# A change to a kernel

A Trainium2 kernel in raw Bass. Each change is traced through the code before it is run; then its result is given, and at the end why.

## The inputs

From the reference program:

~~~python
D_MODEL = 1024
BATCH = 1
SEQ = 512
DEPTH = 2
D_MLSTM = D_MODEL
N_MLSTM_HEADS = 4
MLSTM_HEAD_DIM = D_MLSTM // N_MLSTM_HEADS
D_CONV = D_MODEL
N_CONV_GROUPS = 8
D_MIX = D_MLSTM + D_CONV
D_IN_PROJ = 2 * D_MLSTM + 2 * D_CONV
MLSTM_CONV_K = 4
CONFORMER_CONV_K = 31
CHUNK = 128
D_FF = 4 * D_MODEL
N_ADA = 6
EPS = 1e-6
DEPTH_2 = 1
HEAD_DIM = 64
A_HEADS = 8
A_KV_HEADS = 2
IDX_HEADS = 8
IDX_DIM = 64
TOPK_MAX = 256
B_HEADS = 8
B_KV_HEADS = 2
WINDOW = 128
Q_BLOCK = 128
D_FF_2 = 4 * D_MODEL
ROPE_THETA = 10000.0
RMS_EPS = 1e-6
LN_EPS = 1e-6
A_Q = A_HEADS * HEAD_DIM
A_KV = A_KV_HEADS * HEAD_DIM
IDX_Q = IDX_HEADS * IDX_DIM
B_Q = B_HEADS * HEAD_DIM
B_KV = B_KV_HEADS * HEAD_DIM
SPLIT_SIZES = (A_Q, A_KV, A_KV, IDX_Q, IDX_DIM, IDX_HEADS, B_Q, B_KV, B_KV, D_MODEL, D_MODEL)
D_IN = sum(SPLIT_SIZES)
_drawn_inputs = setup_inputs
def setup_inputs(seed=0):
    out = dict(first_inputs(seed))
    for name, value in second_inputs(seed + 1).items():
        if name != "x":
            out[name + "_2"] = value
    return out
def setup_inputs(seed=0):
    import zlib
    import numpy as np
    out = dict(_drawn_inputs(seed))
    spreads = {}
    factors = {'b_conv_m': 4.332,
     'g_mh': 3.299,
     'b_dw': 3.629,
     'b_cn': 6.398,
     'attn_norm_w_2': 5.682,
     'idx_k_norm_w_2': 8.0,
     'idx_k_norm_b_2': 8.0,
     'sinks_2': 33.28,
     'mlp_norm_w_2': 3.331,
     'final_norm_w_2': 8.011}
    for name, (base, spread) in spreads.items():
        noise = np.random.default_rng([zlib.crc32(name.encode()), seed]).standard_normal(out[name].shape)
        drawn = base * np.exp(spread * noise) if base else spread * noise
        out[name] = __import__('jax').numpy.asarray(drawn.astype(out[name].dtype))
    for name, factor in factors.items():
        out[name] = (out[name] * factor).astype(out[name].dtype)
    return out
~~~

## The kernel

This version passes the check below. Parts that the changes do not touch are left out, as marked.

~~~python
from contextlib import ExitStack
import numpy as np
import concourse.bass as bass
from concourse import mybir
ALU = mybir.AluOpType
ACT = mybir.ActivationFunctionType
F32 = mybir.dt.float32
F32R = mybir.dt.float32r
P = 128
T = 512
D = 1024
NT = D // P
LAYERS = 2
HEADS = 4
BLK = T // P
FF = 4
EPS = 1e-6
MOST = 1e18
DVE_GROUP = 21
NEG = -1e30
CONV_M, CONV_C = 4, 31
CHAINED = 6
SHARED = 6
SHARES = NT - SHARED
TAP_TILE = 2
TAPS = (CONV_C - 1) * SHARES
TAPS_FROM = 11
RING = 4
KC = 4
CW = 256
AHEAD = 3
EARLY = 6
I_GLU, I_XM, I_V, I_Q, I_K, I_GATE, I_Z, I_OUT, I_FF = 0, 16, 24, 26, 28, 30, 32, 40, 56
FF_CHUNKS = 16
LAYER_CHUNKS = I_FF + FF * FF_CHUNKS
GATE_CHUNKS = (I_GATE, I_GATE + 1)
O_GLU, O_XM, O_V, O_Q, O_K, O_VT, O_Z, O_HEAD, O_OUTH, O_FF = 0, 16, 24, 32, 40, 48, 56, 64, 80, 88
FF_TILES = 16
# ... lines 39 to 44 stand in the diff
class Signal:
    def __init__(self, sem, layer=0, group=0):
        self.sem, self.layer, self.group = sem, layer, group
class Place:
    def __init__(self, layer=0, group=None):
        self.layer, self.group = layer, group
    def value(self, signal, n):
        v = n
        if signal.layer:
            v = self.layer * signal.layer + v
        if signal.group and self.group is not None:
            v = self.group * signal.group + v
        return v
class Steps:
    def __init__(self, eng, sem):
        self.eng, self.sem, self.n, self.loops, self.began = eng, sem, 0, [], []
    def did(self, instruction):
        instruction.then_inc(self.sem, 1)
        self.n += 1
        return self.n
    def wait(self, n=None):
        v = self.n if n is None else n
        for register, per in self.loops:
            v = register * per + v
        self.eng.wait_ge(self.sem, v)
    def enter(self, register, per):
        self.loops.append((register, per))
        self.began.append(self.n)
    def leave(self, times):
        _, per = self.loops.pop()
        start = self.began.pop()
        assert self.n - start == per, (self.eng, self.n - start, per)
        self.n = start + per * times
class Region:
    def __init__(self, tensors, starts):
        self.tensors, self.starts = tensors, starts
    def __getitem__(self, at):
        rows, columns = at
        k = max(k for k in range(len(self.tensors)) if self.starts[k] <= columns.start)
        start = self.starts[k]
# ... lines 85 to 90 left out
class Plan:
# ... lines 92 to 96 left out
    def chunk(self, tiles, finished=()):
        for at, n in finished:
            self.tile[n] = self.used[-1] + at + 1
        self.used.append(self.used[-1] + tiles)
# ... lines 101 to 108 left out
    def token_group(self, n):
# ... lines 110 to 112 left out
        for h in range(2):
            for c in range(NT // 2 - 1):
                self.chunk(2)
            self.used.append(self.used[-1] + 2)
# ... lines 117 to 171 left out
for _o in ROPED:
    ROPE_SUMS.append((ROPE_SUMS[-1] if ROPE_SUMS else 0) + (4 if _o in (U_AK, U_BK) else 1))
# ... lines 174 to 203 left out
def program(nc, w, out):
    ctx = ExitStack()
    with ctx:
# ... lines 207 to 215 left out
        SA, SB_, SC, SD = 0, SLOT, 2 * SLOT, 3 * SLOT
        SE = SD + NT * AROW
        SF = SE + NT * XROW + ROWS_ROOM
        SG, SH = SF + SLOT, SF + 2 * SLOT
# ... lines 220 to 222 left out
        for k, (start, end) in enumerate(zip(starts, starts[1:])):
            with nc.sbuf_tensor(f"slot{k}_f", [P, end - start], F32) as slot_f:
                slots_f.append(slot_f)
            slots_r.append(sb(f"slot{k}_r", [P, end - start], F32R))
# ... lines 227 to 248 left out
        ada_acc = sb("ada_acc", [P, T])
        scale = sb("scale", [P, 4 * NT])
        shift = sb("shift", [P, 2 * NT])
        cact = sb("cact", [P, NT])
# ... lines 253 to 265 left out
        gate_pick = ident_sums[:]
        PB = [ps(f"product{i}") for i in range(4)]
        PM = [ps(f"side{i}") for i in range(4)]
# ... lines 269 to 279 left out
        def ada_raw(slot, b):
            return region_f[:, slot + b * 4 * T:slot + (b + 1) * 4 * T].rearrange("p (k c) -> p k c", k=4)
        FIRST_RAW = [SG, SC, SD, SE, SG, SF, SG, SF]
        vtok = region_f[:, SF:SF + BLK * D].rearrange("p (s c) -> p s c", s=BLK)
        first_rows = [ada_acc[:], sqt[:, 0, :]]
        def first_columns(k):
            return PM[1][:, 4 * k:4 * k + 4]
        max_row = ada_acc[0:HEADS, :]
# ... lines 288 to 291 left out
        one_row = ones[0:HEADS, 0:1].to_broadcast([HEADS, T])
# ... lines 293 to 340 left out
        first_loaded = [Signal(sem(f"first_ada_loaded{k}")) for k in range(ADA_GLU)]
# ... lines 342 to 347 left out
        ada_used = Signal(sem("ada_used"), 0, ADA_GROUP)
        ada_summed = Signal(sem("ada_summed"), 0, ADA_GROUP)
        ada_cols = Signal(sem("ada_columns"), 0, ADA_GROUP)
# ... lines 351 to 459 left out
        dve_sem = sem("vector_steps")
# ... lines 461 to 488 left out
        def wait(eng, place, signal, n):
            eng.wait_ge(signal.sem, place.value(signal, n))
# ... lines 491 to 507 left out
        def _(sp):
# ... lines 509 to 511 left out
            def load(plan, i, src, dst=None):
# ... lines 513 to 515 left out
                sp.dma_start(slot if dst is None else dst(slot), src).then_inc(loaded[chunk_slot(i)].sem, 16)
# ... lines 517 to 526 left out
            def load_ada(layer, columns, k, slot=SG, halves=(0, 1)):
                for b in halves:
                    wait(sp, place, (ada_used, ada_summed)[b], k + 1)
                    settled(sp)
                    src = w["w_ada"][layer, b * 4 * P:(b + 1) * 4 * P, columns]
                    sp.dma_start(ada_raw(slot, b), rows_of(src)).then_inc(ada_loaded[b].sem, 16)
# ... lines 533 to 553 left out
            def load_first(unit):
                for b in range(2):
                    src = w["w_ada"][0, b * 4 * P:(b + 1) * 4 * P, unit_cols(unit)]
                    sp.dma_start(ada_raw(FIRST_RAW[unit], b), rows_of(src)).then_inc(first_loaded[unit].sem, 16)
# ... lines 558 to 560 left out
            def load_params(l):
# ... lines 562 to 564 left out
                def param(dst, src):
                    sp.dma_start(dst, src).then_inc(params_loaded.sem, 16)
# ... lines 567 to 574 left out
            for l in range(LAYERS):
# ... lines 576 to 586 left out
                def whole_unit(k, freed_by=None):
                    if l == 0:
                        if freed_by is not None:
                            wait(sp, place, ada_summed, freed_by + 2)
# ... lines 591 to 675 left out
        def _(pool):
# ... lines 677 to 694 left out
            pool.sem_inc(ada_used.sem, 1)
            pool.sem_inc(ada_summed.sem, 1)
# ... lines 697 to 791 left out
        def _(act):
            steps = Steps(act, act_sem)
            def high_part(place, plan, i):
# ... lines 795 to 799 left out
                act.activation(whole(ring_high[:, s, :, :], n), whole(ring_f[:, s, :, :], n),
                               ACT.Copy).then_inc(high_ready.sem, 1)
# ... lines 802 to 835 left out
            def split_high(place, n, ahead, move=None, value=lambda t: va[:, t % 2, :], begin=None):
                for t in range(NT):
# ... lines 838 to 844 left out
                    else:
                        ins = act.activation(tile_r(SA, t), value(t), ACT.Copy)
# ... lines 847 to 864 left out
            def hidden_high(place, o0, t):
                wait_taken(act, place, o0 + t)
                act.activation(tile_r(SC, t), va[:, t % 2, :], ACT.Copy).then_inc(fh_ready.sem, 1)
            def conv_high(place, t):
                wait(act, place, ca_ready, t + 1)
                act.activation(tile_r(SD, t), tile(SC, t), ACT.Copy).then_inc(cah_ready.sem, 1)
# ... lines 871 to 878 left out
                def make(self, place, n):
                    for u in range(self.made, min(self.made + n, TAPS)):
                        k, t = 1 + u // SHARES, TAP_TILE + u % SHARES
                        if u >= 4:
                            wait(act, place, tap_used, u - 3)
                        at = V_WDW + k * NT + t
                        act.activation(tap[u % 4], gated(t, k, T), ACT.Identity,
                                       scale=cols[:, at:at + 1]).then_inc(tap_ready.sem, 1)
                    self.made = min(self.made + n, TAPS)
            act.wait_ge(consts.sem, 1)
            act.wait_ge(c_cols.sem, 1)
            act.activation(cact[:], PM[0][:, 0:NT], ACT.Silu).then_inc(c_act.sem, 1)
            act.wait_ge(x_loaded.sem, 16 * BLK)
            for s in range(BLK):
                ins = act.activation(region_f[:, SF + s * D:SF + (s + 1) * D], x_rows[:, s, :], ACT.Square,
                                     accum_out=x_sums[:, s:s + 1])
            steps.did(ins)
            square_root_next()
            deviation(Place(), x_sums, D, root_ready)
            def first_rows_out(k):
                wait(act, Place(), ada_used, k + 2)
                if k >= 2:
                    wait(act, Place(), ada_cols, k - 1)
                act.activation(first_rows[k % 2], PM[0 if k % 2 == 0 else 3][:], ACT.Copy).then_inc(ada_summed.sem, 1)
            for l in range(LAYERS):
                place = Place(l)
                cols = param_cols[l]
                ahead = Ahead(LAYER, AHEAD if l else 0)
                if l == 0:
                    for k in range(2):
                        first_rows_out(k)
                        ahead.upto(place, k + 1)
                if l:
                    split_high(place, 0, ahead, lambda t: shift[:, t:t + 1], passing)
                else:
                    def last_rows_out():
                        first_rows_out(2)
                        first_rows_out(3)
                    split_high(place, 0, ahead, lambda t: shift[:, t:t + 1], begin=last_rows_out)
                taps = Taps()
# ... lines 919 to 924 stand in the diff
                            taps.make(place, 2)
                        wait_done(act, place, LAYER, o_glub(t))
                        act.activation(tile(SC, t), bank(o_glub(t))[:], ACT.Sigmoid).then_inc(taken[o_glub(t) % 4].sem, 1)
                    if p > 1:
                        taps.make(place, 2)
                    ahead.of(place, I_GLU + 4 * p + 2)
                    if p > 1:
                        taps.make(place, 2)
                    ahead.of(place, I_GLU + 4 * p + 3)
                    if p > 1:
                        taps.make(place, 2)
                def silu_short(t):
                    wait(act, place, c4_ready, t + 1)
                    act.activation(tile(SF, t), tile(SF, t), ACT.Silu,
                                   bias=cols[:, V_BCM + t:V_BCM + t + 1]).then_inc(xc_ready.sem, 1)
                wait(act, place, ada_summed, 1 + (ADA_GLU if l == 0 else 2 * ADA_UNITS))
                for t in range(NT):
                    o = O_XM + t
                    ahead.of(place, I_XM + t)
                    if t % 2 == 0:
                        taps.make(place, 2)
                    wait_done(act, place, LAYER, o)
                    steps.did(act.activation(xm(t, CONV_M - 1, T), bank(o)[:], ACT.Copy))
                    steps.wait()
                    act.activation(tile_r(SG, t), bank(o)[:], ACT.Copy).then_inc(xmh_ready.sem, 1)
                    if t % 2:
                        taps.make(place, 2)
                    if t >= 3:
                        silu_short(t - 3)
                for hd in range(HEADS):
                    taps.make(place, 1)
                    for t in (2 * hd, 2 * hd + 1):
                        o = O_V + t
                        ahead.of(place, I_V + hd // 2)
                        if 5 + t < NT:
                            silu_short(5 + t)
                        wait_done(act, place, LAYER, o)
                        wait_taken(act, place, O_XM + t)
                        act.activation(xm(t, CONV_M - 1, T), bank(o)[:], ACT.Copy).then_inc(taken[o % 4].sem, 1)
                    for t in (2 * hd, 2 * hd + 1):
                        wait(act, place, xc_ready, t + 1)
                        act.activation(tile_r(SG, t), tile(SF, t), ACT.Copy).then_inc(xch_ready.sem, 1)
                for t in range(NT):
# ... lines 968 to 970 left out
                    act.activation(tile(SH, t), bank(o)[:], ACT.Copy).then_inc(taken[o % 4].sem, 1)
                    if t % 2:
                        taps.make(place, 1)
                for hd in range(HEADS):
                    ahead.of(place, I_K + hd // 2)
                    wait_done(act, place, LAYER, O_K + 2 * hd + 1)
                    for t in (2 * hd, 2 * hd + 1):
                        o = O_K + t
                        act.activation(tile(SG, t), bank(o)[:], ACT.Copy).then_inc(taken[o % 4].sem, 1)
                    taps.make(place, 2)
                for j in range(8):
# ... lines 982 to 985 left out
                    for half, signal in ((0, vhalf_ready), (1, taken[o % 4])):
                        hd = 2 * (j % 2) + half
                        at = j // 2 * HEADS + hd
                        act.activation(vtok[:, j // 2, hd * 2 * P:(hd + 1) * 2 * P], bank(o)[:, half * 2 * P:(half + 1) * 2 * P],
                                       ACT.Copy, accum_out=v_sums[:, at:at + 1]).then_inc(signal.sem, 1)
# ... lines 991 to 1003 left out
                for t in range(NT):
# ... lines 1005 to 1007 left out
                    if t == 2:
                        wait(act, place, acol_done, 1)
                        act.activation(a_cols, PM[1][:, 0:BLK * HEADS], ACT.Copy).then_inc(acol_ready.sem, 1)
# ... lines 1011 to 1029 left out
                def conv_share(t):
                    o = o_outa(t)
                    wait_done(act, place, LAYER, o)
                    act.activation(tile(SA, t), bank(o)[:], ACT.Copy).then_inc(taken[o % 4].sem, 1)
# ... lines 1034 to 1076 left out
                def head_out_high(t):
                    wait(act, place, hy_ready, t + 1)
                    act.activation(tile_r(SF, t), va[:, t % 2, :], ACT.Copy).then_inc(hyh_ready.sem, 1)
# ... lines 1080 to 1092 left out
                mlp_group(Place(l, FF - 1), LAYER, Ahead(LAYER, I_FF + EARLY), I_FF, O_FF,
                          lambda *found: output_stats(place, 1, SE, lambda t: scale[:, 3 * NT + t:3 * NT + t + 1], *found))
# ... lines 1095 to 1097 left out
            def swap(src, dst, signal, quadrants=4):
                for q in range(quadrants):
                    p0, p1 = q * 32, (q ^ 1) * 32
                    act.activation(dst[p0:p0 + 32, :], src[p1:p1 + 32, :], ACT.Copy).then_inc(signal.sem, 1)
# ... lines 1102 to 1112 left out
            act.activation(ik_raw, bank(U_IK)[0:IK, :], ACT.Copy).then_inc(taken[U_IK % 4].sem, 1)
# ... lines 1114 to 1126 left out
            def token_values(k, o):
                ahead.of(place, CHUNK_OF[PAIR_OF[o]])
                wait_done(act, place, SECOND, o)
                act.activation(relu_s[k], bank(o)[:], ACT.Copy).then_inc(taken[o % 4].sem, 1)
            def values_out(k):
                act.wait_ge(vt_done.sem, k + 1)
                act.activation(VT[k], PM[3][:], ACT.Copy).then_inc(vt_ready.sem, 1)
# ... lines 1134 to 1161 left out
            def scores_out(u):
# ... lines 1163 to 1166 left out
                act.activation(PT[u % 4][:, 0:n], PM[2 + u % 2][:, 0:n], ACT.Copy).then_inc(pt_ready[0].sem, 1)
# ... lines 1168 to 1180 left out
            def output_out(wd):
# ... lines 1182 to 1184 left out
                if wd < 4:
                    act.activation(ot_part(region_r, B_HIGH, wd), src, ACT.Copy).then_inc(ot_high.sem, 1)
                else:
                    act.activation(ot_part(region_f, OUT_A, wd), src, ACT.Copy).then_inc(taken[o % 4].sem, 1)
            def gate_out(t):
                o = u_gate(t)
                wait_done(act, place, SECOND, o)
                act.activation(tile(SF, t), bank(o)[:], ACT.Copy).then_inc(taken[o % 4].sem, 1)
# ... lines 1193 to 1217 left out
            for t in range(4):
                act.activation(tile_r(SA, t), region_f[:, OUT_A + t * T:OUT_A + (t + 1) * T],
                               ACT.Copy).then_inc(ot_rounded.sem, 1)
# ... lines 1221 to 1223 left out
            for t in range(NT):
# ... lines 1225 to 1230 left out
                act.activation(tile_r(SH, t), va[:, t % 2, :], ACT.Copy).then_inc(mix_high.sem, 1)
            def rows_out(t):
                wait(act, place, xt_done, NT + t + 1)
                act.activation(XT[:, :, t * P:(t + 1) * P], PM[t % 4][:].rearrange("p (s c) -> p s c", s=BLK),
                               ACT.Copy).then_inc(x_ready.sem, 1)
# ... lines 1236 to 1238 left out
                wait_taken(act, place, U_OUT + t)
                gain = param_cols[LAYERS - 1][:, NT + t:NT + t + 1]
                act.activation(tile_r(SA, t), X[:, t, :], ACT.Identity, scale=gain).then_inc(hh_ready.sem, 1)
                if t in (3, 5):
                    rows_out(t - 3)
                    rows_out(t - 2)
            for t in range(4, NT):
                rows_out(t)
            ahead = Ahead(SECOND, J_FF + AHEAD, J_FF)
            ahead.upto(Place(LAYERS, 0), EARLY)
            def square_sums(k, s, part, signal):
                at = s % 2 * D // 2 if part.shape[1] < D else 0
                return act.activation(squares_2[:, at:at + part.shape[1]], part, ACT.Square,
                                      accum_out=square_cols(k)[:, s:s + 1]).then_inc(signal.sem, 1)
            with act.Fori(0, FF - 1) as g:
                steps.enter(g, 0)
                mlp_group(Place(LAYERS, g), SECOND, Ahead(SECOND, J_FF + EARLY), J_FF, U_FF)
                steps.leave(FF - 1)
            def last_rows(ready, weights):
                for t in range(5):
                    weights(t)
                for n in range(2 * BLK):
                    h, s = n // BLK, n % BLK
                    ready(n)
                    if n >= 2:
                        act.wait_ge(root_ready.sem, 1 + n - 1)
                    square_sums(1 + h, s, XT[:, s, h * T:(h + 1) * T], root_ready)
                act.wait_ge(final_ready.sem, BLK + 1)
                act.activation(root[:, 0:BLK], PM[3][:, 2 * P:2 * P + BLK], ACT.Sqrt).then_inc(root_ready.sem, 1)
                wait(act, place, r_small, 2)
                for s in range(BLK):
                    act.activation(out_rows[:, s, 0:T], out_rows[:, s, 0:T], ACT.Identity,
                                   scale=final_inv[:, s:s + 1]).then_inc(out_ready[0].sem, 1)
            mlp_group(Place(LAYERS, FF - 1), SECOND, Ahead(SECOND, J_FF + EARLY), J_FF, U_FF, last_rows, J_FF + FF_CHUNKS)
        @block.vector
        def _(dve):
            steps = Steps(dve, dve_sem)
            pending = []
            def ada_take():
                while pending:
# ... lines 1279 to 1285 stand in the diff
                    if k < ADA_GLU:
                        wait(dve, place, first_loaded[k], 32)
                    else:
                        wait(dve, place, ada_loaded[b], 16 * (k + 1 - ADA_GLU))
                    for kk in range(4):
                        c_col = cact[:, 4 * b + kk:4 * b + kk + 1]
                        if b and kk == 3:
                            ada_take()
                        if b + kk:
                            if kk:
                                steps.wait()
                            else:
                                wait(dve, place, ada_used, k + 2)
                            ins = dve.scalar_tensor_tensor(ada_acc[:] if b and kk == 3 else PM[0][:], ada_raw(slot, b)[:, kk, :],
                                                           c_col, PM[0][:], ALU.mult, ALU.add)
                        else:
                            ins = dve.tensor_scalar(PM[0][:], ada_raw(slot, b)[:, kk, :], c_col, None, ALU.mult)
                        if kk < 3:
                            steps.did(ins)
                        elif b == 0:
                            ins.then_inc(ada_used.sem, 1)
                        else:
                            ins.then_inc(ada_summed.sem, 1)
                pending.append((place, k, dst))
            def inverse_root(v, q, r, y, signal):
                steps.did(dve.reciprocal(y, r))
                steps.wait()
                steps.did(dve.tensor_tensor(q, v, y, ALU.mult))
                steps.wait()
                steps.did(dve.scalar_tensor_tensor(q, q, -0.5, y, ALU.mult, ALU.mult))
                steps.wait()
                dve.scalar_tensor_tensor(y, q, 1.5, y, ALU.add, ALU.mult).then_inc(signal.sem, 1)
            def refine(sums, n, count, signal, found=None):
                r, y = root[:, 0:count], inv_cols[:, 0:count]
                v, q = sums[:, 2 * P:2 * P + count], sums[:, 3 * P:3 * P + count]
                found = sums[:, 0:count] if found is None else found
                steps.did(dve.tensor_scalar(v, found, 1.0 / n, EPS, ALU.mult, ALU.add))
                inverse_root(v, q, r, y, signal)
            def normalise(place, gain, move, last_gains):
                wait(dve, place, r_ready, 1)
# ... lines 1326 to 1363 left out
            def gain_columns(b, dst):
                steps.wait()
                g = scale[:, dst * NT + CHAINED:(dst + 1) * NT]
# ... lines 1367 to 1453 left out
            def conv_pair(place, t0, taps, weight, src, dst, bias, signal, counted, begin=0, end=None, beside={}):
                end = taps if end is None else end
                steps.wait()
                for k in range(begin, end):
                    if k in beside:
                        beside[k]()
                    for t in (t0, t0 + 1):
                        wk = cols[:, weight + k * NT + t:weight + k * NT + t + 1]
                        running = PM[2 + t % 2][:]
                        sum_in = tile(dst, t) if k == begin else running
                        sum_out = tile(dst, t) if k == end - 1 else running
# ... lines 1465 to 1484 left out
            steps.did(dve.tensor_tensor(gate_pick, ident[:, 0:8], ident[:, 40:48], ALU.add))
            for at in (80, 120):
                steps.wait()
                steps.did(dve.tensor_tensor(gate_pick, gate_pick, ident[:, at:at + 8], ALU.add))
# ... lines 1489 to 1507 left out
            for l in range(LAYERS):
                place = Place(l)
                md, cols = mod[l], param_cols[l]
                def pre_mixer(md, cols):
                    steps.wait()
                    steps.did(dve.tensor_tensor(md[:, 0:16], md[:, 0:16], cols[:, V_BADA:V_BADA + 16], ALU.add))
                    steps.wait()
                    steps.did(dve.scalar_tensor_tensor(scale[:, 0:NT], md[:, 8:16], 1.0, cols[:, V_GPREM:V_GPREM + NT],
                                                       ALU.add, ALU.mult))
                    steps.did(dve.tensor_copy(shift[:, 0:NT], md[:, 0:NT]))
                def add_bias(a, b):
                    steps.wait()
                    steps.did(dve.tensor_tensor(md[:, a:b], md[:, a:b], cols[:, V_BADA + a:V_BADA + b], ALU.add))
                    steps.wait()
                def gate_gain(dst, m, g):
                    steps.did(dve.tensor_tensor(scale[:, dst * NT:(dst + 1) * NT], md[:, m * NT:(m + 1) * NT],
                                                cols[:, g:g + NT], ALU.mult))
                def post_mixer():
                    gate_gain(1, 2, V_GPOSTM)
                    gain_columns(0, 1)
                    steps.did(dve.tensor_copy(shift[:, NT:2 * NT], md[:, 3 * NT:4 * NT]))
                def pre_hidden():
                    steps.did(dve.scalar_tensor_tensor(scale[:, 2 * NT:3 * NT], md[:, 4 * NT:5 * NT], 1.0,
                                                       cols[:, V_GPREF:V_GPREF + NT], ALU.add, ALU.mult))
                if l == 0:
                    def half_gains(c, md):
                        steps.did(dve.tensor_tensor(md, md, cols[:, V_BADA + 8 + c:V_BADA + 12 + c], ALU.add))
                        steps.wait()
                        steps.did(dve.scalar_tensor_tensor(scale[:, c:c + 4], md, 1.0, cols[:, V_GPREM + c:V_GPREM + c + 4],
                                                           ALU.add, ALU.mult))
                        steps.wait()
                    def half_shifts(c, md):
                        steps.did(dve.tensor_tensor(shift[:, c:c + 4], md, cols[:, V_BADA + c:V_BADA + c + 4], ALU.add))
                    def last_gains():
                        wait(dve, place, ada_cols, ADA_FIRST)
                        half_shifts(4, first_columns(2))
                        half_gains(4, first_columns(3))
                    wait(dve, place, ada_cols, 2)
                    half_shifts(0, first_columns(0))
                    half_gains(0, first_columns(1))
                    normalise(place, lambda t: scale[:, t:t + 1], lambda t: shift[:, t:t + 1], last_gains)
                steps.did(dve.memset(region_f[:, SD:SE].rearrange("p (t c) -> p t c", t=NT)[:, :, 0:CONV_C - 1], 0.0))
                steps.did(dve.memset(region_f[:, SE:SE + NT * XROW].rearrange("p (t c) -> p t c", t=NT)[:, :, 0:CONV_M - 1], 0.0))
                def modulation(k, slot=SG):
                    if l == 0:
                        ada_unit(place, k, md[:, 4 * k:4 * k + 4], slot)
                def glu(p):
                    for t in (2 * p, 2 * p + 1):
                        o = o_glua(t)
                        wait_taken(dve, place, o_glub(t))
                        wait_done(dve, place, LAYER, o)
                        dve.tensor_tensor(gated(t, CONV_C - 1, T), bank(o)[:], tile(SC, t),
                                          ALU.mult).then_inc(taken[o % 4].sem, 1)
                    for t in (2 * p, 2 * p + 1):
                        wait_taken(dve, place, o_glua(t))
                def xm_low(*tiles):
                    for t in tiles:
                        o = O_XM + t
                        wait(dve, place, xmh_ready, t + 1)
                        dve.tensor_tensor(tile_r(SH, t), bank(o)[:], tile_r(SG, t).bitcast(F32),
                                          ALU.subtract).then_inc(taken[o % 4].sem, 1)
                def xc_low(*tiles):
                    for t in tiles:
                        wait(dve, place, xch_ready, t + 1)
                        dve.tensor_tensor(tile_r(SF, t), tile(SF, t), tile_r(SG, t).bitcast(F32),
                                          ALU.subtract).then_inc(xcs_ready.sem, 1)
                if l:
                    add_bias(16, 48)
                    post_mixer()
                    pre_hidden()
                    gate_gain(3, 5, V_GPOSTF)
                    gain_columns(1, 3)
                modulation(4, FIRST_RAW[4])
                modulation(5, FIRST_RAW[5])
                glu(0)
                long_conv(place, 0, 0, 14)
                glu(1)
# ... lines 1585 to 1591 stand in the diff
                    long_conv(place, 0, 29)
                    long_conv(place, 4, 0, 12)
                glu(3)
                ada_take()
                if l == 0:
                    add_bias(16, 32)
                    post_mixer()
                cut = (0, 7, 9, 10, 10, 13) if l == 0 else (12, 19, 22, 24, 26, 28)
                for p in range(4):
                    if cut[p] < cut[p + 1]:
                        long_conv(place, 4, cut[p], cut[p + 1])
                    xm_low(2 * p, 2 * p + 1)
                    short_conv(place, 2 * p)
                xc_low(0, 1, 2, 3)
                long_conv(place, 4, cut[4], cut[5])
                xc_low(4, 5, 6, 7)
                long_conv(place, 4, cut[5])
                def bias_gates():
                    wait(dve, place, gates_done, 1)
                    wait(dve, place, vtr_done, 8)
                    dve.tensor_scalar(gate_parts, PM[0][:], bgate_all, None, ALU.add).then_inc(gates_biased.sem, 1)
                def gate_rows():
                    wait(dve, place, gates_biased, 1)
                    wait(dve, place, lsig_ready, 1)
                    steps.did(dve.scalar_tensor_tensor(glf, forget_gates, 0.0, gu, ALU.min, ALU.subtract))
                    steps.wait()
                    steps.did(dve.tensor_tensor_scan(gb, one_row, glf, 0.0, ALU.mult, ALU.add))
                    steps.wait()
                    wait(dve, place, ig_done, 1)
                    steps.did(dve.tensor_tensor(a_row, input_gates, gb, ALU.subtract))
                    steps.wait()
                    steps.did(dve.tensor_tensor_scan(max_row, a_row, a_row, 0.0, ALU.max, ALU.max))
                    steps.wait()
                    for s in range(BLK):
                        block_s = slice(s * P, (s + 1) * P)
                        dve.tensor_tensor(floor_rows[32 * s:32 * s + HEADS, :], gb[:, block_s], max_row[:, block_s],
                                          ALU.add).then_inc(mrow_ready.sem, 1)
                def centre_conv(*tiles):
                    for t in tiles:
                        wait(dve, place, cmean, t + 1)
# ... lines 1632 to 1672 left out
                def floor_squares():
                    wait(dve, place, head_done, 3 * HEADS)
                    wait(dve, place, em_ready, 1)
                    met, found = floor_rows[:], PM[1][:, 0:P]
                    steps.did(dve.scalar_tensor_tensor(met, found, -1.0, met, ALU.mult, ALU.max))
                    steps.wait()
                    steps.did(dve.tensor_tensor(met, found, met, ALU.max))
# ... lines 1680 to 1751 left out
                for t in range(NT):
                    o = O_OUTH + t
                    if t % 2 == 0:
                        modulation(ADA_GLU + t // 2, SB_)
# ... lines 1756 to 1766 left out
                ada_take()
# ... lines 1768 to 1773 left out
                with dve.Fori(0, FF - 1) as g:
# ... lines 1775 to 1777 left out
                    def between(n):
                        if n < ADA_GROUP:
                            ada_unit(inner, ADA_UNITS + n, mod[1][:, bass.ds(g * (4 * ADA_GROUP) + 4 * n, 4)])
                        else:
                            ada_take()
# ... lines 1783 to 1785 left out
                def last_between(n):
                    if l == 0:
# ... lines 1788 to 1790 left out
                        else:
                            ada_take()
# ... lines 1793 to 1807 left out
            def rope(r, dst):
# ... lines 1809 to 1817 left out
                for to, p0, p1 in dst:
# ... lines 1819 to 2023 left out
        def _(pe):
# ... lines 2025 to 2075 left out
            def spread(dst, columns):
                for s in range(BLK):
                    ins = pe.matmul(dst[:, s * P:(s + 1) * P], columns[:, s:s + 1].to_broadcast([P, P]), ident[:],
                                    start=True, stop=True)
                return ins
            def quarter_sums(dst, q, r, squares, start, stop):
                return pe.matmul(dst[32 * q:32 * q + 32, 0:P], one_hot[:, 7 - r:39 - r], squares, start=start, stop=stop)
            def quarter_spread(dst, q, r):
                rows_q = slice(32 * q, 32 * q + 32)
                return pe.matmul(dst, row_pick[rows_q, r:r + 1].to_broadcast([32, P]), inv_cols[rows_q, :],
                                 start=True, stop=True)
            def keep_busy(side, n):
                for _ in range(n):
                    pe.matmul(side[:], ident[:], ones[:, 0:1].to_broadcast([P, T]), start=True, stop=True)
            def narrow(dst, at, step, src, moving, start=False, stop=False):
                n = moving.shape[1]
                for s in range(BLK):
                    c = at + step * s
                    ins = pe.matmul(dst[:, c:c + n], src[:, s * P:(s + 1) * P], moving, start=start and s == 0,
                                    stop=stop and s == BLK - 1)
                return ins
            def chained_sums(place, b):
                wait(pe, place, y_sums, 2 * (CHAINED - 1) * (b + 1))
                narrow(PM[3], 0, 2, out_square(b, 0), ones[:, 0:1], start=True)
                narrow(PM[3], 1, 2, gained_square(b, 0), ones[:, 0:1])
                wait(pe, place, cross_ready, 3 * b + 1)
                narrow(PB[1], 0, 1, cross(b, 0), ones[:, 0:1], start=True)
            def boundary(place, b):
                for t in range(CHAINED, NT):
                    last = t == NT - 1
                    wait(pe, place, y_sq, NT * b + t + 1)
                    ins = narrow(PM[3], 0, 2, out_square(b, t), one_gain[:, b, t - CHAINED, :], stop=last)
                    if last:
                        ins.then_inc(y_summed.sem, 1)
                    wait(pe, place, cross_ready, 3 * b + t - CHAINED + 2)
                    ins = narrow(PB[1], 0, 1, cross(b, t), ones[:, 0:1], stop=last)
                ins.then_inc(cross_summed.sem, 1)
                wait(pe, place, y_rstd, b + 1)
                spread(PM[1], inv_cols[:, 0:BLK]).then_inc(y_spread.sem, 1)
                keep_busy(PB[0], 1)
                wait(pe, place, x_rstd, b + 1)
                spread(PM[2], inv_cols[:, BLK:2 * BLK]).then_inc(x_spread.sem, 1)
                keep_busy(PB[0], 3)
            def params_columns(place, l):
                wait(pe, place, params_loaded, 16 * PARAM_DMAS)
                settled(pe)
                for r, n in ((0, V_BCN + NT), (1, P), (2, P), (3, (CONV_C - 28) * NT)):
                    ins = pe.transpose(params_bank(l)[:, r * P:r * P + n], rows[l][0:n, r, :], ident[0:n, 0:n])
                ins.then_inc(cols_done.sem, 1)
            def first_sums(k):
                unit, side = FIRST_UNITS[k], PM[0 if k % 2 == 0 else 3]
                wait(pe, Place(), first_loaded[unit], 32)
                for b in range(2):
                    for q in range(4):
# ... lines 2130 to 2135 stand in the diff
                    ins = pe.matmul(first_columns(k)[:, c:c + 1], first_rows[k % 2][:, c * P:(c + 1) * P], gate_pick[:, 0:1],
                                    start=True, stop=True)
                ins.then_inc(ada_cols.sem, 1)
            def ada_columns(place, k):
                wait(pe, place, ada_summed, k + 2)
                for c in range(4):
                    ins = pe.matmul(PM[1][:, c:c + 1], ada_acc[:, c * P:(c + 1) * P], ones[:, 0:1], start=True, stop=True)
                ins.then_inc(ada_cols.sem, 1)
            def mlp_group(place, plan, i0, o0, k0, between=None, amid=None):
                h = Need(lambda k: wait(pe, place, hs_ready, 8 + k + 1))
                use_quad(place, plan, i0, o0, (SA, SB_), h)
                for p in range(2, 4):
                    use_pair(place, plan, i0 + 2 * p, o0 + 2 * p, (SA, SB_), h)
                f = Need(lambda k: wait(pe, place, fs_ready, k0 + k + 1))
                for p in range(4):
                    use_pair(place, plan, i0 + 8 + 2 * p, o0 + NT + 2 * p, (SC, SD), f, amid if p == 3 else None)
                    if between is not None:
                        between(p)
            pe.wait_ge(consts.sem, 1)
            pe.wait_ge(c_loaded.sem, 16)
            pe.transpose(PM[0][:, 0:NT], c_rows, ident[0:NT, 0:NT]).then_inc(c_cols.sem, 1)
            for t in range(NT):
                if t == 0:
                    pe.wait_ge(x_loaded.sem, 16 * BLK)
                if t >= 4:
                    pe.wait_ge(x_ready.sem, t - 3)
                for s in range(BLK):
                    ins = pe.transpose(PB[t % 4][:, s * P:(s + 1) * P], x_rows[:, s, t * P:(t + 1) * P], ident[:])
                ins.then_inc(xt_done.sem, 1)
            for l in range(LAYERS):
                place = Place(l)
                if l == 0:
                    pe.wait_ge(c_act.sem, 1)
                    first_sums(0)
                    wait(pe, place, r_small, 1)
                    spread(PM[2], inv_cols[:, 0:BLK]).then_inc(r_ready.sem, 1)
                    wait(pe, place, x_ready, 5)
                    params_columns(place, 0)
                    first_columns_out(0)
                    first_sums(1)
                    first_columns_out(1)
                    keep_busy(PM[0], 3)
                def normed(k):
                    if l == 0 and k == 2:
                        first_sums(2)
                        first_sums(3)
                    if l == 0 and k == 3:
                        first_columns_out(2)
                        first_columns_out(3)
                    wait(pe, place, hs_ready, k + 1)
                h = Need(normed)
                for p in range(4):
                    if p == 0:
                        use_quad(place, LAYER, I_GLU, O_GLU, (SA, SB_), h)
                    else:
# ... lines 2191 to 2197 stand in the diff
                    wait_taken(pe, place, O_XM + k)
                def xc_split(k):
                    wait(pe, place, xcs_ready, k + 1)
                for i0, o0, ready, slots in ((I_V, O_V, xm_split, (SG, SH)), (I_Q, O_Q, xc_split, (SG, SF)),
                                             (I_K, O_K, xc_split, (SG, SF))):
                    x = Need(ready)
                    for c in range(2):
                        use_chunk(place, LAYER, i0 + c,
                                  [(o0 + 2 * hd + e, [(2 * (hd - 2 * c) + kt, e * P, slots, 2 * hd + kt)
                                                      for kt in range(2)], True, True)
                                   for hd in (2 * c, 2 * c + 1) for e in range(2)], x)
                def value_transposes(j):
                    if j == 0:
                        for t in range(4, NT):
                            wait_taken(pe, place, O_V + t)
                    wait_bank(pe, place, O_VT + j)
                    for q in range(4):
                        ins = pe.transpose(bank(O_VT + j)[:, q * P:(q + 1) * P],
                                           xm(4 * (j % 2) + q, CONV_M - 1 + j // 2 * P, P), ident[:])
                    ins.then_inc(vtr_done.sem, 1)
                moved = 0
                for i, kinds in ((I_GATE, (0, 1)), (I_GATE + 1, (2,))):
                    wait_loaded(pe, place, i)
                    weights = gate_weights(ring_f[:, chunk_slot(i), :, :], 2 * len(kinds))
                    for a, kind in enumerate(kinds):
                        o0 = (O_Q, O_K, O_V)[kind]
                        for dt in range(2):
                            for hd in range(HEADS):
                                t = 2 * hd + dt
                                wait_taken(pe, place, o0 + t)
                                src = (tile(SH, t), tile(SG, t), xm(t, CONV_M - 1, T))[kind]
                                ins = pe.matmul(PM[0][32 * hd:32 * hd + 32, :], weights[:, 2 * a + dt, :], src,
                                                start=kind == 0 and dt == 0, stop=kind == 2 and dt == 1)
                            if a == len(kinds) - 1 and dt == 1:
                                ins.then_inc(done.sem, 1)
                            for _ in range(2 if kind == 2 else 1):
                                value_transposes(moved)
                                moved += 1
                wait_used(pe, place, LAYER, I_GATE + 1)
                pe.sem_inc(gates_done.sem, 1)
# ... lines 2238 to 2261 left out
                pe.matmul(forget_gates, gate_pick[:, HEADS:2 * HEADS], gate_parts, start=True, stop=True).then_inc(fg_done.sem, 1)
                pe.matmul(input_gates, gate_pick[:, 0:HEADS], gate_parts, start=True, stop=True).then_inc(ig_done.sem, 1)
# ... lines 2264 to 2285 left out
                def stabiliser(hd):
# ... lines 2287 to 2290 left out
                    pe.matmul(PM[0][:], neg_ident[:, hd:hd + 1].to_broadcast([HEADS, P]), max_row,
# ... lines 2292 to 2392 left out
                for p in range(4):
                    use_half(place, LAYER, I_OUT + 8 + 2 * p, O_OUTH + 2 * p, (SF, SG), 0, y)
                    if l == 0 and p:
                        ada_columns(place, ADA_GLU + p - 1)
# ... lines 2397 to 2400 left out
                if l == 0:
                    ada_columns(place, ADA_GLU + 3)
                boundary(place, 0)
                def between_in(inner):
                    def between(p):
                        if p < ADA_GROUP:
                            ada_columns(inner, ADA_UNITS + p)
# ... lines 2408 to 2624 left out
~~~

## The check

Each version is built for the chip and then run in the instruction-level simulator with its race detector on. The run must end, and the outputs must be finite and agree with the reference within bounds. A version can fail by a data race, a semaphore race, a deadlock, NaN or inf, wrong values, a read of memory that it has not written, or a refusal by the build. The simulator fills memory that was never written with NaN and refuses most reads of bytes that still belong to an earlier tile. The race detector takes semaphore waits and drains, with what follows from them, as order. Queue order serves between TensorE's matmuls and transposes, except in the row-tile case below; on another engine it does not order a compute instruction's write after an earlier compute instruction's read, whatever the distance. It also counts as data races, when nothing orders them, two engines on one PSUM bank and 32-partition quadrant, reads included; two matmuls from different row tiles of one tiling mode into one bank and quadrant; and two Pool instructions in which different Q7 cores both read or both write the same 16 partitions, the cores being counted from each operand's start partition. A wait on an engine's compute instruction covers its earlier compute instructions. Most reads of SBUF or PSUM bytes last written under another tensor's name are refused, padding included.

## Change 1, to the kernel above

~~~diff
--- before.py
+++ after.py
@@ -39,6 +39,7 @@
 LAYER_TILES = O_FF + FF * FF_TILES
 ADA_FIRST, ADA_GLU, ADA_UNITS, ADA_GROUP = 4, 8, 12, 3
 FIRST_UNITS = (0, 2, 1, 3)
+GLU_UNIT = 7
 V_BADA, V_GPREM, V_GPOSTM, V_GPREF, V_GPOSTF, V_BCM, V_GMH, V_BDW, V_GCN, V_BCN = 0, 48, 56, 64, 72, 80, 88, 96, 104, 112
 V_WCM, V_WDW = 128, 160
 PARAM_DMAS = 15
@@ -919,6 +920,10 @@
                 for p in range(4):
                     for t in (2 * p, 2 * p + 1):
                         ahead.of(place, I_GLU + 4 * p + t % 2)
+                        if l == 0 and t == NT - 2:
+                            wait(act, place, ada_used, GLU_UNIT + 2)
+                            wait(act, place, ada_cols, GLU_UNIT)
+                            act.activation(ada_acc[:], PM[0][:], ACT.Copy).then_inc(ada_summed.sem, 1)
                         if t == 4:
                             taps.first(place)
                         if p > 1 and t % 2 == 0:
@@ -1279,7 +1284,8 @@
                     place, k, dst = pending.pop()
                     wait(dve, place, ada_cols, k + 1)
                     settled(dve)
-                    steps.did(dve.tensor_copy(dst, PM[1][:, 0:4]))
+                    found = PM[1][:, 4:8] if k == GLU_UNIT else PM[1][:, 0:4]
+                    steps.did(dve.tensor_copy(dst, found))
             def ada_unit(place, k, dst, slot=SG):
                 wait(dve, place, ada_summed, k + 1)
                 for b in range(2):
@@ -1585,7 +1591,9 @@
                 modulation(6, FIRST_RAW[6])
                 long_conv(place, 0, 14, 22 if l == 0 else 29)
                 glu(2)
-                modulation(7, FIRST_RAW[7])
+                ada_take()
+                if l == 0:
+                    pending.append((place, GLU_UNIT, md[:, 4 * GLU_UNIT:4 * GLU_UNIT + 4]))
                 if l == 0:
                     long_conv(place, 0, 22)
                 else:
@@ -2130,6 +2138,18 @@
                         ins = pe.matmul(side[32 * q:32 * q + 32, :], cact[:, 4 * b + q:4 * b + q + 1].to_broadcast([P, 32]),
                                         ada_raw(FIRST_RAW[unit], b)[:, q, :], start=b == 0, stop=b == 1)
                 ins.then_inc(ada_used.sem, 1)
+            def unit_sums(place):
+                wait(pe, place, first_loaded[GLU_UNIT], 32)
+                for b in range(2):
+                    for q in range(4):
+                        ins = pe.matmul(PM[0][32 * q:32 * q + 32, :], cact[:, 4 * b + q:4 * b + q + 1].to_broadcast([P, 32]),
+                                        ada_raw(FIRST_RAW[GLU_UNIT], b)[:, q, :], start=b == 0, stop=b == 1)
+                ins.then_inc(ada_used.sem, 1)
+            def unit_columns(place):
+                wait(pe, place, ada_summed, GLU_UNIT + 2)
+                for c in range(4):
+                    ins = pe.matmul(PM[1][:, 4 + c:5 + c], ada_acc[:, c * P:(c + 1) * P], gate_pick[:, 0:1], start=True, stop=True)
+                ins.then_inc(ada_cols.sem, 1)
             def first_columns_out(k):
                 wait(pe, Place(), ada_summed, k + 2)
                 for c in range(4):
@@ -2191,7 +2211,12 @@
                         use_pair(place, LAYER, I_GLU + 4 * p, o_glub(2 * p), (SA, SB_), h)
                         use_pair(place, LAYER, I_GLU + 4 * p + 2, o_glua(2 * p), (SA, SB_), h)
                     if l == 0:
-                        ada_columns(place, ADA_FIRST + p)
+                        if ADA_FIRST + p == GLU_UNIT:
+                            unit_columns(place)
+                        else:
+                            ada_columns(place, ADA_FIRST + p)
+                        if ADA_FIRST + p == GLU_UNIT - 1:
+                            unit_sums(place)
                 for p in range(4):
                     use_pair(place, LAYER, I_XM + 2 * p, O_XM + 2 * p, (SA, SB_), h)
                 def xm_split(k):
~~~

### Trace

1. The diff, hunk by hunk.
- Hunk 1: constant `GLU_UNIT = 7`.
- Hunk 2 (ScalarE): at `l == 0`, `t == 6`, waits `ada_used >= 9` and `ada_cols >= 7`, copies `PM[0]` to `ada_acc`, increments `ada_summed`.
- Hunk 3 (VectorE): `ada_take` reads `PM[1][:, 4:8]` for unit 7.
- Hunk 4 (VectorE): `modulation(7, ...)` goes; `ada_take()` and a `pending` entry for unit 7 take its place.
- Hunk 5 (TensorE): `unit_sums` (reads `cact` and `ada_raw(SF, b)`, writes `PM[0]`, increments `ada_used`); `unit_columns` (reads `ada_acc` and `gate_pick`, writes `PM[1][:, 4:8]`, increments `ada_cols`).
- Hunk 6 (TensorE): `unit_sums` after `ada_columns(place, 6)` at `p == 2`; `unit_columns` replaces `ada_columns(place, 7)` at `p == 3`.

2. Semaphore counts in layer 0. Pool sets `ada_used` and `ada_summed` to 1.
- `ada_used`: `first_sums(0..3)` give 2 to 5; VectorE units 4, 5, 6 give 6, 7, 8; `unit_sums` gives 9.
- `ada_summed`: `first_rows_out(0..3)` give 2 to 5; VectorE units give 6, 7, 8; the new ScalarE copy gives 9.
- `ada_cols`: `first_columns_out` gives 1 to 4; `ada_columns(4..6)` give 5, 6, 7; `unit_columns` gives 8.
Each total equals the old one, so `wait(act, place, ada_summed, 1 + ADA_GLU)` = 9 and unit 8's wait for 9 keep their constants.

3. Can `ada_used >= 9` be met by a different increment? VectorE makes increment 8 at the end of half 0 of unit 6. `unit_sums` is issued behind `ada_columns(place, 6)`, whose `wait(pe, place, ada_summed, k + 2)` is 8. That value comes from the last VectorE instruction of unit 6, and a wait on it covers the earlier ones. The next VectorE increment belongs to unit 8, behind `ada_summed >= 9`. Value 9 has one source. Likewise `ada_summed` 9 follows `ada_used >= 9`, hence follows 8.

4. `PM[0]`. Does `unit_sums` overwrite it under VectorE's unit 6? The last VectorE read of `PM[0]` is the `scalar_tensor_tensor` at `b == 1`, `kk == 3`, which carries `ada_summed` 8; the wait of step 3 closes this. ScalarE reads after `ada_used >= 9`, attached to the last matmul; the Trainium skill, "PSUM — Partial Sum Buffer", states that matmuls start and complete in program order and that an increment attached to the matmul itself, as here, fires on its completion. The next printed writer is the gate matmul into `PM[0][32 * hd:...]`, behind `unit_columns` and its wait `ada_summed >= 9`. Accumulation: `b == 0` starts four groups in four quadrants, `b == 1` adds; the same page states that groups in different quadrants of a bank are independent. All eight matmuls contract 128 rows, so only column tiles differ.

5. `ada_acc`. ScalarE overwrites it at `t == 6`. The earlier reader is `ada_columns(place, 6)`, covered by `ada_cols >= 7`. The earlier writer is unit 6, covered through steps 3 and 4. `unit_columns` reads after `ada_summed >= 9`. The later printed writer is the scan into `max_row`, on VectorE after the `ada_take()` behind `glu(3)`, which waits `ada_cols >= 8`. Ordered on all sides.

6. Values. After the copy, rows `32q..32q+31` of `ada_acc` hold the sum over k-tiles `q` and `4 + q`. `gate_pick[:, 0]` adds `ident` columns 0, 40, 80, 120, one row in each quadrant (0-31, 32-63, 64-95, 96-127). The column sum is therefore the total over all eight k-tiles. All 128 rows and 512 columns are written before the copy. Operands are fp32, output in PSUM, 512 columns, one bank: legal. `FIRST_RAW[7] = SF` is loaded under `first_loaded[7]`, awaited at 32.

7. Slot `SF` after unit 7. The next printed writer is the short convolution on VectorE (its body is left out), after the `ada_take()` with `ada_cols >= 8`; that increment follows `unit_sums` on TensorE. Closed by that wait.

8. `PM[1]`: what ordered the old `ada_columns(place, 7)` after VectorE's take of unit 6? In `ada_unit`, `if b and kk == 3: ada_take()` ran the copy out of `PM[1][:, 0:4]` just before the instruction that increments `ada_summed` to 9. TensorE waited for 9, a VectorE increment, which covered the copy. That link leaves with `modulation(7, ...)`.

9. The new order. VectorE: `glu(2)`, then `ada_take()` pops unit 6, waits `ada_cols >= 7`, reads `PM[1][:, 0:4]` on all 128 partitions, and the copy increments only `dve_sem`. TensorE at `p == 3`: two `use_pair` calls, then `unit_columns`, which waits `ada_summed >= 9` and writes `PM[1][:, 4:8]`. That increment now comes from ScalarE, whose waits are `ada_used >= 9` and `ada_cols >= 7`, both TensorE increments. The latest VectorE instruction in that chain is the end of unit 6, before `glu(2)`.

10. Does a `taken` wait bring the order in? The bodies of `use_pair`, `o_glua` and `o_glub` are left out. The printed increments bound it: VectorE's increments before the take come from `glu(2)`, tiles 4 and 5, which precede the copy. After the copy come `long_conv(place, 0, 22)` and `glu(3)`. `glu(3)` waits for the `p == 3` products themselves, so the `p == 3` pairs cannot wait on its increments, and `unit_columns` follows those pairs with no further wait. No printed TensorE or ScalarE line between `glu(2)` and `t == 6` waits on `dve_sem` or on a signal of the long convolution; `taps.make` waits `tap_used` only from `u >= 4`, and its incrementer is left out.

11. Do the disjoint columns help? Columns 0:4 and 4:8 lie in the same 2 KiB bank and the same four quadrants. The Trainium skill, "PSUM — Partial Sum Buffer", reports collisions between a TensorE write and a VectorE read on disjoint columns of one bank and quadrant, and the check counts such a pair as a data race. The read of unit 6's columns and the write of unit 7's columns are an unordered pair.

12. Remaining places. Deadlock: ScalarE at `t == 6` needs `unit_sums`, which needs the `p == 2` pairs and unit 6; unit 6 precedes `glu(2)` and needs `ada_cols >= 6` from `p == 1`. The `p == 2` weights are requested by `ahead.of` before `t == 6`. At `t == 6`, `ahead.of(place, I_GLU + 12)` stands before the new waits; its body is left out. The later take of unit 7 waits `ada_cols >= 8` and is covered for `ada_columns(8)` by unit 8's VectorE increment. In layer 1 the added `ada_take()` finds `pending` empty after `last_between`.

13. Weighing. Counts, values, `PM[0]`, `ada_acc` and `SF` close. One fault stands: the TensorE write to `PM[1][:, 4:8]` against the VectorE read of `PM[1][:, 0:4]`, with no printed wait between them. The detector goes by waits, so it should report the pair on any schedule, although the values would be right. The doubt is an indirect order through the left-out bodies of step 10. The forecast is a PSUM bank conflict.

Verdict before the run: it fails with a data race (chance of passing: 20 in 100).

### Result

The version failed with a data race.

~~~text
PsumBankConflict: PSUM bank conflict (core 0): PE WRITE(side1) and the earlier DVE READ(side1) both use PSUM bank 5, partitions 0-31, and nothing orders them: the earlier instruction is DVE instruction #123 and engine PE is only synchronized with DVE instructions through #122.
Prior Instruction I-5356 : DVE TensorCopy out=[dt.float32@mod0_set+24:[[48, 128], [1, 4]]] in=[dt.float32@side1_set:[[512, 128], [1, 4]]]  update:S[vector_steps]++1
Current Instruction I-9633 :  PE Matmult wait:S[ada_summed]>=9 out=[dt.float32@side1_set+4:[[512, 128], [1, 1]]] in=[dt.float32@ident_sums_set:[[8, 128], [1, 1]], dt.float32@ada_acc_set:[[512, 128], [1, 128]]] start_tensor_calc=True stop_tensor_calc=True tile_size=(128, 128) tile_position=(0, 0) 
~~~

## Trying a fix

Steps 8 to 11 found this: `PE Matmult wait:S[ada_summed]>=9` writing `side1+4` is `unit_columns`; `DVE TensorCopy` #123 is unit 6's take. PE reaches DVE only through #122, likely the last product of `glu(2)`, so the take must precede those products, whose increments already reach PE.

~~~diff
--- before.py
+++ after.py
@@ -1591,6 +1591,6 @@
                 modulation(6, FIRST_RAW[6])
                 long_conv(place, 0, 14, 22 if l == 0 else 29)
+                ada_take()
                 glu(2)
-                ada_take()
                 if l == 0:
                     pending.append((place, GLU_UNIT, md[:, 4 * GLU_UNIT:4 * GLU_UNIT + 4]))
~~~

The two `glu(2)` increments of `taken` now follow the copy, and the `p == 3` pairs likely wait for them before `unit_columns`. No count changes. The earlier take waits `ada_cols >= 7`, which needs the `p == 2` pairs and unit 6 but not `glu(2)`, so no cycle shows. What remains is the left-out `wait_bank` path and a possible hidden race around `unit_sums`; the message's #122 makes the former small. Chance of passing: 88 in 100.

The patched version passed the check.

The run confirms that the take of unit 6 before `glu(2)` orders the pair; the patched version was not run on a chip. It cures the fault. The cause's "must precede" is too strong: a signal on the take, awaited before `unit_columns`, would serve too. The waits of the `p == 3` pairs are a guess at left-out lines. Given up: `glu(2)` now waits for `ada_cols >= 7` and cannot overlap `ada_columns(place, 6)`.

## Why change 1 failed

The deciding rule, in the check and in the Trainium skill, "PSUM — Partial Sum Buffer": two engines on one bank and quadrant need an order, disjoint columns included. Before the change the copy stood ahead of unit 7's last VectorE product, whose increment TensorE awaited. That page reports error status 1004 and wrong reads when such accesses overlap, so a run of the failing version on a chip could go wrong; none was made.

The trace in hindsight. Steps 8 and 9 found the lost link and step 11 decided it.

Step 13 says "although the values would be right". That holds only while the two accesses do not overlap in time; the PSUM page reports wrong data for colliding reads on a chip.

The doubt of steps 10 and 13, an indirect order through left-out bodies, is settled by the message: TensorE's order stops one instruction short of the copy. Steps 7, 10 and 12 rested partly on left-out lines (the short convolution, `use_pair`, the `tap_used` incrementer, `ahead.of`, `last_between`). The patched version keeps those lines, and its run named no second fault.

To carry over. When the increment of a semaphore moves from one engine to another, list the earlier instructions of the old engine that a wait on it covered, and check what they read or wrote against the waiter's later accesses, unless another wait still orders them. In PSUM, compare by bank and quadrant, reads included: other columns of the same bank and quadrant do not separate two engines.
